# Layer stack with attention, convolution, PEER, mixture of experts, differential attention

A Trainium2 kernel in Tile, and a series of changes to it. Each change is traced through the code, then its result is given.

`Kern` keeps the 256 by 1024 activations in `self.x` as two blocks of 128 rows, and each phase adds to them or normalises them. Most weights arrive by DMA in tiles 2048 columns wide, are split into high and low `F32R` parts, and go through `mm3`, which issues three matmuls per product into PSUM tiles, many of them of tag `pm`. Where a normalised `self.x` enters `phase_e`, `transpose_affine` applies gain and bias to a transposed copy for the projections, and `affine_rows` applies them on gpsimd to `self.x` itself, which is the residual. `moe` gives each of 16 experts 64 places, and `moe_dense` stands under `tc.If(rv > 0)` for the case that an expert has more tokens. Tile derives the semaphores from each tile's reads and writes, and a tile waits for a slot of its tag before its first write.

## The inputs

The reference program's inputs, by name, type and shape:

~~~text
x: float32 [1, 256, 1024]
positions: int32 [1, 256]
norm_mix: float32 [1, 1024]
w_in: float32 [1, 1024, 9728]
conv_w: float32 [1, 3, 1024]
w_conv_out: float32 [1, 1024, 1024]
w_attn_out: float32 [1, 512, 1024]
gate_bias: float32 [1, 2, 1024]
w_out: float32 [1, 1024, 1024]
norm_ffn: float32 [1, 1024]
peer_w_query: float32 [1, 1024, 2048]
peer_sub_keys: float32 [1, 8, 2, 128, 128]
peer_down: float32 [1, 16384, 1024]
peer_up: float32 [1, 16384, 1024]
final_norm: float32 [1024]
a_w_pw1_2: float32 [1, 1024, 2048]
a_b_pw1_2: float32 [1, 2048]
a_w_dw_2: float32 [1, 31, 1024]
a_b_dw_2: float32 [1, 1024]
a_ln_g_2: float32 [1, 1024]
a_ln_b_2: float32 [1, 1024]
a_w_pw2_2: float32 [1, 1024, 1024]
a_b_pw2_2: float32 [1, 1024]
w_kv_2: float32 [1024, 2048]
b_w_q_2: float32 [1, 1024, 1024]
b_lambda_2: float32 [1, 4, 64]
b_subln_g_2: float32 [1, 128]
b_w_o_2: float32 [1, 1024, 1024]
rel_bias_2: float32 [32, 8]
ln_mix_g_2: float32 [2, 1024]
ln_mix_b_2: float32 [2, 1024]
ln_ffn_g_2: float32 [2, 1024]
ln_ffn_b_2: float32 [2, 1024]
router_w_2: float32 [1024, 16]
router_bias_2: float32 [16]
moe_w_gate_2: float32 [2, 16, 1024, 512]
moe_w_up_2: float32 [2, 16, 1024, 512]
moe_w_down_2: float32 [2, 16, 512, 1024]
~~~

## The kernel

This version passes the check below. Parts that the changes do not touch are left out, as marked.

~~~python
import math
from contextlib import ExitStack
import numpy as np
import concourse.bass as bass
import concourse.tile as tile
from concourse import mybir
F32 = mybir.dt.float32
F32R = mybir.dt.float32r
F16 = mybir.dt.float16
I32 = mybir.dt.int32
U32 = mybir.dt.uint32
AF = mybir.ActivationFunctionType
OP = mybir.AluOpType
AX = mybir.AxisListType
PSUM = bass.MemoryType.PSUM
DRAM = bass.MemoryType.DRAM
D = 1024
S = 256
NEG = -1.0e30
TWO_PI = 2.0 * math.pi
ALPHA = 4.0 ** 0.25
GATE_SCALE = 1024.0
LAMBDA_INIT = 0.8 - 0.6 * math.exp(-0.3)
def pack_t(w, n=512):
    K, N = w.shape
    a = w.reshape(K // 512, 4, 128, N // n, n).transpose(3, 0, 2, 1, 4)
    return np.ascontiguousarray(a).reshape(N // n, K // 512, 128, 4 * n)
def pack_w(w):
    K, N = w.shape
    a = w.reshape(K // 128, 128, N // 128, 128).transpose(2, 1, 0, 3)
    return np.ascontiguousarray(a).reshape(N // 128, 128, K)
def pairs(a, n=2):
    return a.reshape(a.shape[0] // n, n, 128, a.shape[2])
def interleave(a, b, w=256):
    n = a.shape[1] // w
    parts = []
    for i in range(n):
        parts += [a[:, i * w:(i + 1) * w], b[:, i * w:(i + 1) * w]]
    return np.concatenate(parts, axis=1)
def cols(v):
    return np.ascontiguousarray(np.asarray(v).reshape(-1, 128).T)
SP = {}
# ... lines 43 to 86 left out
def mask_consts():
    c = np.zeros((128, 3, 128), np.float32)
    c[:, 0] = np.arange(128)[:, None] < np.arange(128)[None, :]
    c[:, 1] = 1.0
    c[:, 2] = np.eye(128)[::-1]
    return c.reshape(128, 384)
def pack_e(w):
    L, E, K, N = w.shape
    a = w.reshape(L, E // 2, 2, 4, K // 512, 128, N).transpose(0, 1, 3, 5, 2, 4, 6)
    return np.ascontiguousarray(a).reshape(L, E // 2, 4, 128, 2048)
# ... lines 97 to 140 left out
class Kern:
    def __init__(self, tc, I, out, dbg=None):
        self.tc, self.nc, self.I, self.out, self.dbg = tc, tc.nc, I, out, dbg or {}
    def pool(self, es, name, bufs=1, space=None, **kw):
        a = dict(name=name, bufs=bufs, **kw)
        if space is not None:
            a["space"] = space
        return es.enter_context(self.tc.tile_pool(**a))
    def setup(self, es):
        nc = self.nc
        self.cst = self.pool(es, "cst")
        I = self.I
        self.x = self.cst.tile([128, 2, D], F32, name="x")
        for tt in range(2):
            (nc.sync, nc.scalar)[tt].dma_start(self.x[:, tt], I["x"][tt * 128:(tt + 1) * 128, :])
        self.con = self.cst.tile(list(I["consts"].shape), F32, name="con")
        nc.sync.dma_start(self.con, I["consts"])
        self.small = self.cst.tile(list(I["small"].shape), F32, name="small")
# ... lines 159 to 161 left out
        self.mhalf = self.cst.tile([128, 1], F32, name="mhalf")
        nc.vector.memset(self.mhalf, -0.5)
        self.ss = self.cst.tile([128, 2, 2], F32, name="ss")
    def new_xt(self, pool, tag):
        self.XH, self.XL = (pool.tile([128, 8, S], F32R, tag=tag, name=n) for n in ("XH", "XL"))
    def sp(self, name, j=0):
        at, n = SP[name]
        return self.small[:, at + j:at + j + 1]
    def squares(self, tt, n, junk=None):
        xs, ss = self.x[:, tt, n * 512:(n + 1) * 512], self.ss[:, tt, n:n + 1]
        if junk is not None:
            self.nc.vector.tensor_tensor_reduce(junk, xs, xs, 1.0, 0.0, OP.mult, OP.add, ss)
        else:
            junk = self.jk.tile([128, 512], F16, tag="junk", name="junk")
            self.last_sq = self.nc.scalar.activation(junk, xs, AF.Square, accum_out=ss)
    def rms_norm(self, sb, xn):
        nc = self.nc
        v = sb.tile([128, 2], F32, tag="rmsv", name="v")
        nc.vector.tensor_tensor(v, self.ss[:, :, 0], self.ss[:, :, 1], OP.add)
        nc.vector.tensor_scalar(v, v, 1.0 / D, 1e-6, op0=OP.mult, op1=OP.add)
        r = sb.tile([128, 2], F32, tag="rmsr", name="r")
# ... lines 183 to 187 left out
    def transpose_split(self, ps, xn, gain, tag=("pm",)):
        nc = self.nc
        for kp in range(4):
            p = ps.tile([128, 2, S], F32, tag=tag[kp % len(tag)], name="pt")
# ... lines 192 to 201 left out
    def split(self, src, hi, lo):
        self.nc.scalar.copy(hi, src)
        self.nc.vector.tensor_sub(lo, src, hi.bitcast(F32))
    def load(self, src, n=2048):
        raw = self.raw.tile([128, 2048], F32, tag="raw", name="raw")[:, :n]
# ... lines 207 to 211 left out
    def part(self, raw, at, eng=None):
        if self.ready:
            return self.ready.pop(0)
        hi = self.spl.tile([128, 512], F32R, tag="hi", name="hi")
        lo = self.spl.tile([128, 512], F32R, tag="lo", name="lo")
# ... lines 217 to 221 left out
    def parts_ahead(self, engs):
        raw = self.stream()
        self.st_n -= 1
        return [self.part(raw, 512 * n, eng) for n, eng in enumerate(engs)]
    def mm3(self, ps, sh, sl, mh, ml, start, stop):
        mm = self.nc.tensor.matmul
        mm(ps, sh, mh, start=start, stop=False)
        mm(ps, sh, ml, start=False, stop=False)
        mm(ps, sl, mh, start=False, stop=stop)
    def t_parts(self, acc, raw, at, xh, xl, k0, nk, last, eng=None, first=0):
        for j in range(nk):
            hi, lo = self.part(raw, at + j * 512, eng=eng[j % len(eng)] if eng else None)
            k = k0 + j
            for tt in range(2):
                t = slice(tt * 128, (tt + 1) * 128)
                self.mm3(acc[tt], xh[:, k, t], xl[:, k, t], hi, lo, start=k == first, stop=k == last)
# ... lines 238 to 251 left out
    def proj_t(self, ps, halves, xh, xl, tag="pm", eng=None):
        acc = [ps.tile([128, 512], F32, tag=tag, name="acc") for _ in range(2)]
        for j, src in enumerate(halves):
            self.t_parts(acc, self.load(src), 0, xh, xl, 4 * j, 4, 4 * len(halves) - 1, eng=eng)
        return acc
    def proj_w(self, ps, src, xh, xl, nk=8, tag="pm"):
        raw = self.load(src, nk * 256)
        acc = ps.tile([128, 2, S], F32, tag=tag, name="accw")
        for n in range(2):
            self.w_tile(acc[:, n], raw, n, xh, xl, nk)
        return acc
    def trig(self, sb):
        nc = self.nc
        pi = sb.tile([128, 2], I32, name="posi")
        nc.scalar.dma_start(pi, self.I["pos"])
        pf = sb.tile([128, 2], F32, name="posf")
        self.tc.keep_in_program_order(nc.vector.tensor_copy(pf, pi))
        ang = sb.tile([128, 2, 8], F32, name="ang")
# ... lines 270 to 276 left out
        for name, shift in (("sin", 0.0), ("cos", 0.25)):
            y = sb.tile([128, 2, 8], F32, name="y" + name)
            nc.vector.tensor_scalar(y, ang, 1.0 / TWO_PI, shift, op0=OP.mult, op1=OP.add)
            a = sb.tile([128, 2, 8], F32, name="a" + name)
            nc.vector.tensor_scalar(a, y, magic, None, op0=OP.add)
            n = sb.tile([128, 2, 8], F32, name="n" + name)
            nc.vector.tensor_scalar(n, a, magic, None, op0=OP.subtract)
            r = ang
            for j, c in enumerate((c1, c2, c3)):
                r2 = sb.tile([128, 2, 8], F32, name=f"r{j}{name}")
                nc.vector.scalar_tensor_tensor(r2, n, -c, r, op0=OP.mult, op1=OP.add)
                r = r2
            q = sb.tile([128, 2, 8], F32, name="q" + name)
            nc.vector.tensor_scalar(q, r, shift * TWO_PI, None, op0=OP.add)
            nc.vector.tensor_scalar(q, q, 3.1415925, -3.1415925, op0=OP.min, op1=OP.max)
            t = sb.tile([128, 2, 8], F32, name=name)
            self.tc.keep_in_program_order(nc.scalar.activation(t, q, AF.Sin))
            res.append(t)
        return res
    def rotary(self, sb, t, sin, cos):
        nc = self.nc
        for tt in range(2):
# ... lines 299 to 302 left out
            u = [sb.tile([128, 8, 8], F32, tag=f"rot{j}", name="rot", bufs=2) for j in range(4)]
# ... lines 304 to 309 left out
    def phase_a(self):
        nc, tc, I = self.nc, self.tc, self.I
        with ExitStack() as es:
# ... lines 313 to 315 left out
            self.zero = sb.tile([128, 128], F32, name="zero")
            nc.vector.memset(self.zero, 0.0)
            ps = self.pool(es, "a_ps", bufs=4, space=PSUM)
            pa = self.pool(es, "a_pa", bufs=1, space=PSUM)
            self.hold(ps, 0, src=self.zero)
            xn = sb.tile([128, 2, D], F32, tag="v", name="xn")
# ... lines 322 to 326 left out
            XH, XL = self.XH, self.XL
            mks = sb.tile([128, 768], F32, name="mks")
            nc.scalar.dma_start(mks, I["masks"])
            qT = sb.tile([128, 12, 2, S], F32, name="qT")
            for par in range(2):
                nc.gpsimd.memset(qT[64 - 64 * par:128 - 64 * par, :, par], 0.0)
            kT = sb.tile([128, 12, S], F32, name="kT")
            v = sb.tile([128, 2, 1536], F32, tag="v", name="v")
            def heads(c, t):
                for j2 in range(2):
                    p = ps.tile([128, 2, S], F32, tag="pm", name="pt")
                    for j in range(2):
                        for tt in range(2):
                            cc = (j2 * 2 + j) * 128
                            nc.tensor.transpose(p[:, j, tt * 128:(tt + 1) * 128], t[:, tt, cc:cc + 128], self.ident)
                    at = 4 * (c % 3) + 2 * j2
                    if c < 3:
                        for par in range(2):
                            r = slice(64 * par, 64 * par + 64)
                            nc.scalar.copy(qT[r, at:at + 2, par], p[r])
                    else:
                        nc.scalar.copy(kT[:, at:at + 2], p)
            t = None
            for c in range(9):
                acc = self.proj_t(ps, [I["w_qkv"][c, j] for j in range(2)], XH, XL,
                                  eng=(nc.gpsimd,) if c == 0 else None)
                if c == 0:
                    sin, cos = self.trig(sb)
# ... lines 355 to 360 left out
                t = wk.tile([128, 2, 512], F32, tag="qk", name="qk")
# ... lines 362 to 364 left out
            oH = sb.tile([128, 4, S], F32R, name="oH")
            oL = sb.tile([128, 4, S], F32R, name="oL")
            mk3 = mks.rearrange("p (g n) -> p g n", g=3)
            z = sb.tile([128, 8, S + 2], F32, name="z")
            nc.vector.memset(z[:, :, 0:2], 0.0)
            cv = sb.tile([128, 8, S], F32, name="cv")
            def scores(c, par):
                s = pa.tile([128, 1536], F32, tag="s", name="s")
                for g in range(3):
                    qh, kh = qT[:, 4 * g + c, par], kT[:, 4 * g + c]
                    nc.tensor.matmul(s[:, g * 128:g * 128 + 128], qh[:, 0:128], kh[:, 0:128], start=True, stop=True)
                    nc.tensor.matmul(s[:, 512 + g * 256:768 + g * 256], qh[:, 128:256], kh, start=True, stop=True)
                p = wk.tile([128, 1152], F32, tag="p", name="p")
                mx = wk.tile([128, 2], F32, tag="mx", name="mx")
                ll = wk.tile([128, 2], F32, tag="ll", name="ll")
                nc.vector.tensor_tensor_reduce(p[:, 0:384].rearrange("p (g n) -> p g n", g=3),
                                               s[:, 0:384].rearrange("p (g n) -> p g n", g=3), mk3[:, :, 128:256],
                                               0.125, -3.0e38, OP.add, OP.max, mx[:, 0:1])
                nc.vector.tensor_tensor_reduce(p[:, 384:1152], s[:, 512:1280], mks, 0.125, -3.0e38,
                                               OP.add, OP.max, mx[:, 1:2])
                nc.vector.tensor_scalar(mx, mx, -1.0, None, op0=OP.mult)
                for tt, w in enumerate((slice(0, 384), slice(384, 1152))):
                    nc.scalar.activation(p[:, w], p[:, w], AF.Exp, bias=mx[:, tt:tt + 1], accum_out=ll[:, tt:tt + 1])
                nc.vector.reciprocal(ll, ll)
                for tt, w in enumerate((slice(0, 384), slice(384, 1152))):
                    nc.vector.tensor_scalar(p[:, w], p[:, w], ll[:, tt:tt + 1], None, op0=OP.mult)
                return p
            def transposed(p):
                res = []
                for g in range(3):
                    pt = ps.tile([128, 384], F32, tag="pm", name="pT")
                    for j, a0 in enumerate((g * 128, 384 + g * 256, 512 + g * 256)):
                        nc.tensor.transpose(pt[:, j * 128:(j + 1) * 128], p[:, a0:a0 + 128], self.ident)
                    res.append(wk.tile([128, 384], F32, tag="pts", name="pts", bufs=6))
# ... lines 399 to 403 left out
            def values(c, pts):
                o = pa.tile([128, S], F32, tag="o", name="o")
# ... lines 406 to 415 left out
            def conv(n, cs=[]):
                acc = self.proj_w(ps, I["w_cx"][n], XH, XL)
                if n % 2 == 0:
                    cs[:] = [wk.tile([128, 2, S], F32, tag="cs", name="cs")]
# ... lines 420 to 435 left out
            bH = sb.tile([128, 8, S], F32R, name="bH")
            bL = sb.tile([128, 8, S], F32R, name="bL")
            for j in range(4):
                ab = self.proj_w(ps, I["w_b"][j], XH, XL)
                n2 = slice(2 * j, 2 * j + 2)
                bc = wk.tile([128, 2, S], F32, tag="cs", name="bc")
                nc.vector.tensor_tensor(bc, ab, cv[:, n2], OP.mult)
                self.split(bc, bH[:, n2], bL[:, n2])
            mer = sb.tile([128, 8, S], F32, tag="cv", name="mer")
            for j in range(4):
                n2 = slice(2 * j, 2 * j + 2)
                ag = self.proj_w(ps, I["w_gc"][2 * j], XH, XL)
                sg = wk.tile([128, 2, S], F32, tag="sg", name="sg")
# ... lines 449 to 452 left out
            mH = sb.tile([128, 8, S], F32R, tag="qT", name="mH")
            mL = sb.tile([128, 8, S], F32R, tag="kT", name="mL")
            for j in range(4):
                n2 = slice(2 * j, 2 * j + 2)
                ag = self.proj_w(ps, I["w_ga"][j], XH, XL)
                sg = wk.tile([128, 2, S], F32, tag="sg", name="sg")
# ... lines 459 to 461 left out
                t = wk.tile([128, 2, S], F32, tag="cs", name="t")
# ... lines 463 to 472 left out
    def norm_in(self, sb, ps, gain, tag):
        xn = sb.tile([128, 2, D], F32, tag="xn", name="xn")
        self.rms_norm(sb, xn)
        self.transpose_split(ps, xn, gain, tag=tag)
    def peer_down_block(self, b):
        nc = self.nc
        if b % 2 == 0:
            self.dn_raw = self.raw.tile([128, 2048], F32, tag="raw", name="dn")
            nc.sync.dma_start(self.dn_raw, self.I["peer_dn"][b // 2])
        a = self.psA.tile([128, S], F32, tag="A", name="A")
        for hf in range(2):
            src = self.dn_raw[:, (b % 2) * 1024 + hf * 512:(b % 2) * 1024 + hf * 512 + 512]
            hi = self.sps.tile([128, 512], F32R, tag="hi", name="dhi")
            lo = self.sps.tile([128, 512], F32R, tag="lo", name="dlo")
# ... lines 487 to 495 left out
        else:
            g = self.gap.tile([128, S], F32, tag="gA", name="gA")
        nc.scalar.activation(g, a, AF.Gelu)
        return g
    def peer_up_block(self, b, g, G, acc):
        nc = self.nc
        if b % 2 == 0:
            self.up_raw = self.raw.tile([128, 2048], F32, tag="raw", name="up")
            nc.sync.dma_start(self.up_raw, self.I["peer_up"][b // 2])
        h = self.hp.tile([128, S], F32, tag="h", name="h")
        hh = self.hp.tile([128, S], F32R, tag="hh", name="hh")
        hl = self.hp.tile([128, S], F32R, tag="hl", name="hl")
# ... lines 508 to 511 left out
        for nh in range(2):
            src = self.up_raw[:, (b % 2) * 1024 + nh * 512:(b % 2) * 1024 + nh * 512 + 512]
            hi = self.sps.tile([128, 512], F32R, tag="hi", name="uhi")
            lo = self.sps.tile([128, 512], F32R, tag="lo", name="ulo")
# ... lines 516 to 526 left out
    def peer_route(self, sb, psQ, psG, i1T, i2T, gT):
        nc, I = self.nc, self.I
        sk = sb.tile([128, 16, 128], F32, name="sk")
        nc.scalar.dma_start(sk, I["sub_keys"])
        eg = sb.tile([128, 2, 8, 16], F32, name="eg")
        ii = [sb.tile([128, 2, 128], F32, name=f"i{j}") for j in range(2)]
        io = sb.tile([128, 16], F16, name="io")
        nc.vector.tensor_copy(io, self.con[:, 268:284])
        tvs = []
        for c in range(8):
            raw = self.raw.tile([128, 2048], F32, tag="raw", name="qraw")
            nc.sync.dma_start(raw.rearrange("p (a n) -> p a n", a=2), I["w_qry"][c].rearrange("a p n -> p a n"))
            acc = psQ.tile([128, 2, S], F32, tag="q", name="q")
            for n in range(2):
                self.w_tile(acc[:, n], raw, n, self.XH, self.XL, eng=(nc.gpsimd, (nc.gpsimd, nc.vector)[n]))
            qT = sb.tile([128, 2, S], F32, tag="qT", name="qT", bufs=2)
            nc.scalar.copy(qT, acc)
            if c % 4 == 0:
                tv = sb.tile([128, 2, 4, 2, 16], F32, tag="tv", name="tv", bufs=2)
                ti = sb.tile([128, 2, 4, 2, 16], U32, tag="ti", name="ti", bufs=2)
                tvs.append((tv, ti))
            s = psQ.tile([128, 2, 2, 128], F32, tag="s", name="s")
# ... lines 549 to 552 left out
            for tt in range(2):
                for j in range(2):
                    w = sb.tile([128, 128], F32, tag="w", name="w", bufs=2)
                    self.top16(sb, s[:, tt, j], 128, tv[:, tt, c % 4, j], ti[:, tt, c % 4, j], w)
        for h0 in (0, 4):
            tv, ti = tvs[h0 // 4]
            tf = sb.tile([128, 2, 4, 2, 16], F16, tag="tf", name="tf", bufs=2)
            nc.vector.tensor_copy(tf, ti)
            for tt in range(2):
                one, two = tv[:, tt, :, 0], tv[:, tt, :, 1]
                cs = sb.tile([128, 4, 112], F32, tag="cs", name="cs", bufs=2)
# ... lines 564 to 567 left out
                bs = sb.tile([128, 4, 16], F32, tag="bs", name="bs", bufs=2)
                bp = sb.tile([128, 4, 16], U32, tag="bp", name="bp", bufs=2)
                for h in range(4):
                    w = sb.tile([128, 112], F32, tag="w2", name="w2", bufs=2)
# ... lines 572 to 574 left out
                n64 = lambda name, dt=F32: sb.tile([128, 64], dt, tag=name, name=name, bufs=2)
# ... lines 576 to 588 left out
                for j in range(2):
                    u = sb.tile([128, 64, 16], F16, tag="eq", name="eq", bufs=2)
# ... lines 591 to 601 left out
                sm = sb.tile([128, 4], F32, tag="sm", name="sm", bufs=2)
# ... lines 603 to 606 left out
        for src, dst in ((ii[0], i1T), (ii[1], i2T), (eg2, None)):
            p = psG.tile([128, S], F32, tag="G", name="pt")
# ... lines 609 to 613 left out
            r = sb.tile([128, S], F32, name="gr")
# ... lines 615 to 617 left out
    def peer_gates(self, dst, hf, t0, i1T, i2T, gT, psG):
        nc = self.nc
        U = self.ohp.tile([128, 2, 128, 4], F16, tag="U", name="U")
        E = self.ohp.tile([128, 2, 64, 4], F16, tag="E", name="E")
        V = self.ohp.tile([128, 2, 2, 64, 4], F16, tag="V", name="V")
# ... lines 623 to 631 left out
        p = psG.tile([128, 8, 64], F32, tag="G", name="pG")
# ... lines 633 to 639 left out
    def phase_b(self):
        nc, tc, I = self.nc, self.tc, self.I
        LR, LA, LS = 32, 40, 14
        self.pace = [n + 1 for n in range(16)]
        self.on_pool = lambda b: b < 36
        with ExitStack() as es:
# ... lines 646 to 651 left out
            i1T = sm.tile([128, S], F16, name="i1T")
            i2T = sm.tile([128, S], F16, name="i2T")
            gT = sm.tile([128, 2, S], F16, name="gT")
            self.io4 = sm.tile([128, 128, 4], F16, name="io4")
# ... lines 656 to 658 left out
            xd = self.pool(es, "b_xd", space=DRAM).tile([2, 128, D], F32, name="xd")
            def downs(n):
                while len(done) < min(n, 128):
                    done.append(self.peer_down_block(len(done)))
# ... lines 663 to 677 left out
            gd = self.pool(es, "b_gd", space=DRAM).tile([16, 128, 1024], F32, name="gd")
            G = [gp.tile([128, 16, 32, 16], F32, name=f"G{q}") for q in range(2)]
            acc = [[psU.tile([128, 512], F32, name=f"u{tt}{nh}") for nh in range(2)] for tt in range(2)]
# ... lines 681 to 685 left out
            for b in range(128):
# ... lines 687 to 696 left out
                if later and b >= 10:
                    t0 = later.pop(0)
                    if t0 % 16 == 0:
                        st = gs.tile([128, 64, 16], F32, tag="st", name="st")
# ... lines 701 to 709 left out
    def rows(self, g, name, eng):
        t = self.room([128, 2, D], name)
        r = self.I["rows"]
        eng.dma_start(t, bass.AP(tensor=r.tensor, offset=r.offset + g * D, ap=[[0, 128], [D, 2], [1, D]]))
        return t
    def start_stream(self, pools, free):
        self.st_pools, self.st_free, self.st_kept = pools, free, 0
        self.st_q, self.st_t, self.st_a, self.st_n, self.st_rel, self.st_held = [], [], [], 0, 0, {}
    def slot(self, shape, dt, name, of=None):
        a = self.st_free.pop(self.st_free.index(of) if of in self.st_free else 0)
        return self.st_pools[a].tile(shape, dt, tag="wt", name=name), a
    def room(self, shape, name, dt=F32):
        t, a = self.slot(shape, dt, name, 1)
        self.st_kept = max(0, self.st_kept - 1)
        self.st_held[name] = a
        return t
    def free(self, *names):
        self.st_free += [self.st_held.pop(n) for n in names]
    def fill(self, n=None):
        while self.st_rel < self.st_n:
            self.st_free.append(self.st_a[self.st_rel])
            self.st_rel += 1
        end = len(self.st_q) if n is None else self.st_n + n
        while len(self.st_t) < end and len(self.st_free) > self.st_kept:
            t, a = self.slot([128, 2048], F32, "wt")
            self.st_a.append(a)
# ... lines 736 to 739 left out
            elif len(src.shape) == 3:
                self.nc.sync.dma_start(t.rearrange("p (a n) -> p a n", a=2), src.rearrange("a p n -> p a n"))
            else:
                self.nc.sync.dma_start(t, src)
            self.st_t.append(t)
    def stream(self):
        self.fill()
        self.st_n += 1
        return self.st_t[self.st_n - 1]
    def s_proj_w(self, ps, xh, xl, engs=None, late=0):
        raw = self.stream()
        acc = ps.tile([128, 2, S], F32, tag="pm", name="accw")
        for n in range(2):
            self.w_tile(acc[:, n], raw, n, xh, xl, eng=engs or (self.nc.vector, self.nc.gpsimd), late=n < late)
        return acc
    def s_proj_t(self, ps, xh, xl):
        acc = [ps.tile([128, 512], F32, tag="pm", name="acc") for _ in range(2)]
        for j in range(2):
            self.t_parts(acc, self.stream(), 0, xh, xl, 4 * j, 4, 7, eng=(self.nc.vector, self.nc.gpsimd))
        return acc
    def hold(self, ps, n, tag="pm", src=None):
        t = ps.tile([128, 128], F32, tag=tag, name="hold")
        src = self.ident if src is None else src
        for _ in range(n):
            self.tc.keep_in_program_order(self.nc.tensor.matmul(t, src, src, start=True, stop=True))
    def ln_stats(self, sb):
        n = {}
        for name, w in (("st", 12), ("mv", 2)):
            n[name] = sb.tile([128, 2, w], F32, tag="ln" + name, name=name, bufs=1)
        return n["st"].rearrange("p t (a b) -> p t a b", a=2), n["mv"]
    def ln_rstd(self, sb, stats, eps=1e-5):
        nc = self.nc
        st, mv = stats
        v = sb.tile([128, 2], F32, tag="lnv", name="lnv", bufs=1)
        r = sb.tile([128, 2], F32, tag="lnr", name="lnr", bufs=1)
# ... lines 775 to 779 left out
    def ln_hat(self, sb, dst, parts, stats=None, eps=1e-5):
        nc = self.nc
        if stats is None:
            stats = self.ln_stats(sb)
            for tt in range(2):
# ... lines 785 to 787 left out
        m = sb.tile([128, 1], F32, tag="lnm", name="lnm", bufs=1)
# ... lines 789 to 793 left out
    def halves(self, x):
        return [[x[:, tt, 0:512], x[:, tt, 512:1024]] for tt in range(2)]
    def warm(self, sb, dep, fn):
        t = sb.tile([128, 1], F32, tag="warm", name="warm")
        self.nc.scalar.activation(t, dep, fn)
    def affine_rows(self, gb, steps):
        nc = self.nc
        for n in steps:
            tt, j = n // 2, n % 2
            self.tc.keep_in_program_order(
                nc.gpsimd.tensor_tensor(self.x[:, tt], self.x[:, tt], gb[:, j], (OP.mult, OP.add)[j]))
    def transpose_affine(self, ps, g, b, XT, split):
        nc = self.nc
        for kp in range(4):
            p = ps.tile([128, 2, S], F32, tag="pm", name="pt")
            for k2 in range(2):
                k = 2 * kp + k2
                for tt in range(2):
                    nc.tensor.transpose(p[:, k2, tt * 128:(tt + 1) * 128],
                                        self.x[:, tt, k * 128:(k + 1) * 128], self.ident)
            for k2 in range(2):
                k = 2 * kp + k2
                if k2 and not split:
                    nc.scalar.activation(XT[:, k], p[:, k2], AF.Identity, bias=self.sp(b, k), scale=self.sp(g, k))
                    continue
                self.last_v = nc.vector.tensor_scalar(XT[:, k], p[:, k2], self.sp(g, k), self.sp(b, k),
                                                      op0=OP.mult, op1=OP.add)
                if split:
                    self.last_hi = nc.scalar.activation(self.XH[:, k], p[:, k2], AF.Identity, bias=self.sp(b, k), scale=self.sp(g, k))
                    (nc.gpsimd if k < 6 else nc.vector).tensor_tensor(self.XL[:, k], XT[:, k], self.XH[:, k].bitcast(F32), OP.subtract)
    def phase_c(self):
        nc, I = self.nc, self.I
        with ExitStack() as es:
# ... lines 827 to 852 left out
            gl = sb.tile([128, 8, S + 30], F32, name="gl")
# ... lines 854 to 857 left out
            for j in range(4):
# ... lines 859 to 861 left out
                sg = wk.tile([128, 2, S], F32, tag="sg", name="sg")
# ... lines 863 to 876 left out
            dw = [ps.tile([128, S], F32, tag="pm", name="dw") for _ in on_t]
            for i in range(31):
# ... lines 879 to 881 left out
                else:
                    tap = wk.tile([128, S], F32, tag="tap", name="tap", bufs=4)
# ... lines 884 to 904 left out
            yt = [pt_.tile([128, 512], F32, name=f"yt{i}") for i in range(4)]
# ... lines 906 to 912 left out
            SH = sb.tile([128, 8, S], F32R, tag="gl", name="SH")
            SL = sb.tile([128, 8, S], F32R, name="SL")
            for kp in range(4):
                p = ps.tile([128, 2, S], F32, tag="pm", name="pt")
                k2s = slice(2 * kp, 2 * kp + 2)
                for k2 in range(2):
                    k = 2 * kp + k2
                    for tt in range(2):
                        nc.tensor.transpose(p[:, k2, tt * 128:(tt + 1) * 128],
                                            yh[:, tt, k * 128:(k + 1) * 128], self.ident)
                    nc.scalar.activation(y[:, k], p[:, k2], AF.Silu, bias=self.sp("a_ln_b", k), scale=self.sp("a_ln_g", k))
                self.split(y[:, k2s], SH[:, k2s], SL[:, k2s])
            self.free("fb", "y", "xn")
            stats = self.ln_stats(sb)
            for n in range(2):
                acc = self.s_proj_t(ps, SH, SL)
                for tt in range(2):
                    xs = self.x[:, tt, n * 512:(n + 1) * 512]
                    nc.vector.tensor_add(xs, acc[tt], xs)
                    nc.vector.bn_stats(stats[0][:, tt, n], xs)
            self.hold(ps, 16)
            self.ln_hat(sb, self.x, self.halves(self.x), stats)
    def moe(self, l):
        nc, tc, I = self.nc, self.tc, self.I
        g, b = f"lm_g{l}", f"lm_b{l}"
        with ExitStack() as es:
# ... lines 939 to 942 left out
            XT = sb.tile([128, 8, S], F32, tag="XT", name="XT")
            self.transpose_affine(ps, g, b, XT, False)
            HH = sb.tile([128, 2, D], F32R, name="HH")
            HL = sb.tile([128, 2, D], F32R, name="HL")
            for tt in range(2):
                nc.scalar.copy(HH[:, tt], self.x[:, tt])
                nc.gpsimd.tensor_tensor(HL[:, tt], self.x[:, tt], HH[:, tt].bitcast(F32), OP.subtract)
            lg = ps.tile([128, S], F32, tag="pm", name="lg")
            for k in range(8):
                q = slice(32 * (k % 4), 32 * (k % 4) + 32)
                nc.tensor.matmul(lg[q], self.rw[:, 32 * k:32 * k + 32], XT[:, k], start=k < 4, stop=k >= 4)
            lgs = sb.tile([128, S], F32, name="lgs")
            nc.vector.tensor_copy(lgs[:, 0:128], lg[:, 0:128])
            nc.scalar.copy(lgs[:, 128:256], lg[:, 128:256])
            al = ps.tile([128, 2, 16], F32, tag="pm", name="al")
            for tt in range(2):
                nc.tensor.matmul(al[:, tt], lgs[:, tt * 128:(tt + 1) * 128], self.con[:, 284:300], start=True, stop=True)
            self.hold(ps, 24)
            aff = sb.tile([128, 2, 16], F32, name="aff")
            nc.scalar.activation(aff, al, AF.Sigmoid)
            rb = sb.tile([128, 16], F32, name="rb")
            r = I["r_bias"]
            nc.scalar.dma_start(rb, bass.AP(tensor=r.tensor, offset=r.offset, ap=[[0, 128], [1, 16]]))
            sel = sb.tile([128, 8, 4], F32, name="sel")
            sel2 = sel.rearrange("p (t g) e -> p t (g e)", t=2)
            nc.vector.tensor_add(sel2, aff, rb[:, None, :].to_broadcast([128, 2, 16]))
            pr2 = sb.tile([128, 8, 6], F32, name="pr2")
# ... lines 970 to 972 left out
            gs = sb.tile([128, 2, 4], F32, name="gs")
            nc.vector.tensor_reduce(gs.rearrange("p t g -> p (t g)"), pr2, AX.X, OP.max)
            gm = sb.tile([128, 2], F32, name="gm")
            nc.vector.tensor_reduce(gm, gs, AX.X, OP.max)
            gm2 = sb.tile([128, 2], F32, name="gm2")
# ... lines 978 to 984 left out
            tv = sb.tile([128, 2, 8], F32, name="tv")
            ti = sb.tile([128, 2, 8], U32, name="ti")
# ... lines 987 to 989 left out
            M = sb.tile([128, 2, 16], F32, name="M")
            M2 = sb.tile([128, 2, 16], F32, name="M2")
# ... lines 992 to 995 left out
            pp = ps.tile([128, 2, 16], F32, tag="pm", name="pp")
            nc.tensor.matmul(pp, self.tri[:, 0:128], M, start=True, stop=False)
            nc.tensor.matmul(pp[:, 1], self.tri[:, 128:256], M[:, 0], start=False, stop=True)
            pm = sb.tile([128, 2, 16], F32, name="pm_")
            nc.vector.scalar_tensor_tensor(pm, pp, 1.0, M, op0=OP.add, op1=OP.mult)
            P = {}
            def places(q):
                P[q] = wk.tile([128, 2, 4, 64], F32R, tag="P", name="P")
# ... lines 1004 to 1007 left out
            def gather(q):
                XE = sb.tile([128, 8, S], F32, tag="XE", name="XE")
                for k in range(8):
                    p = ps.tile([128, S], F32, tag="pm", name="xe")
# ... lines 1012 to 1024 left out
            gt = sb.tile([128, 2, 16], F32, name="gt")
            ws = sb.tile([128, 2], F32, name="ws")
            top = sb.tile([128, 1], F32, name="top")
# ... lines 1028 to 1033 left out
            co = [[pc.tile([128, 512], F32, name=f"co{tt}{nh}") for nh in range(2)] for tt in range(2)]
            for pr in range(8):
# ... lines 1036 to 1045 left out
                if pr % 2 == 0 and pr:
                    XE, _ = gather(pr // 2)
# ... lines 1048 to 1055 left out
                for w in range(2):
                    acc = ps.tile([128, 512], F32, tag="pm", name="gu")
# ... lines 1058 to 1065 left out
                if pr == 0:
                    tp = ps.tile([128, 128], F32, tag="pm", name="tp")
                    nc.tensor.transpose(tp, top.to_broadcast([128, 128]), self.ident)
                    over = sb.tile([128, 1], F32, name="over")
                    nc.vector.tensor_reduce(over, tp, AX.X, OP.max)
                    ovi = sb.tile([128, 1], I32, name="ovi")
                    nc.vector.tensor_scalar(ovi, over, 64.5, None, op0=OP.is_gt)
                    keep = sb.tile([128, 1], F32, name="keep")
                    nc.vector.tensor_scalar(keep, over, 64.5, 1.0 / ALPHA, op0=OP.is_lt, op1=OP.mult)
                if pr % 2 == 0:
                    PT = wk.tile([128, 2, S], F32R, tag="PT", name="PT")
                    p = ps.tile([128, 2, S], F32, tag="pm", name="pt")
                    pg = ps.tile([128, 2, 2], F32, tag="pm", name="pg")
# ... lines 1079 to 1085 left out
                    gsl = wk.tile([128, 2], F32, tag="gsl", name="gsl")
# ... lines 1087 to 1089 left out
                h = wk.tile([128, 512], F32, tag="h", name="h")
                nc.scalar.activation(h, hs[0], AF.Silu)
                nc.vector.tensor_tensor(h, hs[1], h, OP.mult)
                p = ps.tile([128, 4, 128], F32, tag="pm", name="pt")
                for f in range(4):
                    nc.tensor.transpose(p[:, f], h[:, f * 128:(f + 1) * 128], self.ident)
                hT = wk.tile([128, 4, 128], F32, tag="hT", name="hT")
                nc.scalar.copy(hT, p)
                yy = [ps.tile([128, 512], F32, tag="pm", name="yy") for _ in range(2)]
# ... lines 1099 to 1105 left out
                for nh in range(2):
                    yh = wk.tile([128, 512], F32R, tag="y", name="yh", bufs=3)
                    yl = wk.tile([128, 512], F32R, tag="y", name="yl", bufs=3)
# ... lines 1109 to 1119 left out
            if l == 0:
                self.hold(ps, 18)
                self.ln_hat(sb, self.x, co, stats, eps)
            else:
                self.finish(sb, co, stats, gb, eps)
    def moe_dense(self, l, ovi, XT, gt, wk, ps):
        nc, tc, I = self.nc, self.tc, self.I
        rv = nc.values_load(ovi[0:1, 0:1], min_val=0, max_val=1)
        with tc.If(rv > 0):
            nc.vector.tensor_scalar(gt, gt, 1.0 / ALPHA, None, op0=OP.mult)
            YT = self.x.rearrange("p t (k s) -> p (t k) s", s=S)
            nc.vector.memset(YT, 0.0)
            for e in range(16):
                hts = []
                for tt in range(2):
                    t = slice(tt * 128, (tt + 1) * 128)
                    hs = []
                    for w in ("m_gate", "m_up"):
                        acc = ps.tile([128, 512], F32, tag="pm", name="dacc")
                        for k in range(8):
                            wb = wk.tile([128, 512], F32, tag="h", name="wb")
                            at = 1024 * (e % 2) + 512 * (k % 2)
                            nc.sync.dma_start(wb, I[w][l, e // 2, k // 2][:, at:at + 512])
                            nc.tensor.matmul(acc, XT[:, k, t], wb, start=k == 0, stop=k == 7)
                        hs.append(acc)
                    h = wk.tile([128, 512], F32, tag="y", name="dh", bufs=3)
                    nc.scalar.activation(h, hs[0], AF.Silu)
                    nc.vector.scalar_tensor_tensor(h, hs[1], gt[:, tt, e:e + 1], h, op0=OP.mult, op1=OP.mult)
                    p = ps.tile([128, 4, 128], F32, tag="pm", name="dpt")
                    for f in range(4):
                        nc.tensor.transpose(p[:, f], h[:, f * 128:(f + 1) * 128], self.ident)
                    hT = wk.tile([128, 4, 128], F32, tag=("hT", "P")[tt], name="dhT")
                    nc.scalar.copy(hT, p)
                    hts.append(hT)
                for nh in range(2):
                    accs = [ps.tile([128, 2, S], F32, tag="pm", name="dy") for _ in range(2)]
                    for f in range(4):
                        wb = wk.tile([128, 512], F32, tag="y", name="wd", bufs=3)
                        at = 1024 * (e % 2) + 512 * nh
                        nc.sync.dma_start(wb, I["m_down"][l, e // 2, f][:, at:at + 512])
                        for k in range(4):
                            for tt in range(2):
                                nc.tensor.matmul(accs[k // 2][:, k % 2, tt * 128:(tt + 1) * 128],
                                                 wb[:, k * 128:(k + 1) * 128], hts[tt][:, f], start=f == 0, stop=f == 3)
# ... lines 1164 to 1167 left out
    def early(self, sb, ps, tag):
        nc, I = self.nc, self.I
        self.lam = self.cst.tile([128, 1], F32, name="lam")
        self.sln = self.cst.tile([128, 1], F32, name="sln")
        lp = sb.tile([128, 2, 2, 64], F32, name="lp")
        r = I["lam"]
        nc.scalar.dma_start(lp, bass.AP(tensor=r.tensor, offset=r.offset, ap=[[0, 128], [1, 256]]))
        pr = sb.tile([128, 2, 64], F32, name="pr")
        keep = self.tc.keep_in_program_order
        keep(nc.vector.tensor_tensor(pr, lp[:, :, 0], lp[:, :, 1], OP.mult))
        sm = sb.tile([128, 2], F32, tag="esm", name="esm")
        nc.vector.tensor_reduce(sm, pr, AX.X, OP.add)
        keep(nc.scalar.activation(sm, sm, AF.Exp))
        nc.vector.tensor_sub(self.lam, sm[:, 0:1], sm[:, 1:2])
        nc.vector.tensor_scalar(self.lam, self.lam, LAMBDA_INIT, None, op0=OP.add)
        nc.vector.tensor_scalar(self.sln, self.sp("subln"), 1.0 - LAMBDA_INIT, None, op0=OP.mult)
        t5 = sb.tile([32, 384], F32, name="t5")
        nc.scalar.dma_start(t5, I["t5"][0:32, :])
        ng = sb.tile([8, 384], F32, name="ng")
        nc.scalar.dma_start(ng, I["t5"][32:40, :])
        rb = sb.tile([32, 8], F32, tag="erb", name="erb")
        nc.scalar.dma_start(rb, I["rel_bias"])
        f = ps.tile([8, 384], F32, tag=tag, name="f")
        keep(nc.tensor.matmul(f, rb, t5, start=True, stop=True))
        fs = sb.tile([8, 384], F32, name="fs")
        nc.vector.scalar_tensor_tensor(fs, f, 8.0, ng, op0=OP.mult, op1=OP.add)
        nc.scalar.dma_start(self.fd, fs)
    def phase_e(self):
        nc, I = self.nc, self.I
        with ExitStack() as es:
# ... lines 1198 to 1204 left out
            XT = sb.tile([128, 8, S], F32, tag="xt", name="XT")
            ready = self.parts_ahead((nc.gpsimd, nc.vector))
            self.transpose_affine(ps, "lf_g0", "lf_b0", XT, True)
            self.ready = ready
            for z in range(2):
                for par in range(2):
                    self.tc.keep_in_program_order(
                        nc.gpsimd.memset(qz[64 - 64 * par:128 - 64 * par, z, :, par], 0.0))
            kT = self.room([128, 8, S], "kT")
            gb = self.rows(4, "gb", nc.sync)
            for j in range(2):
                for h in range(2):
                    with ExitStack() as first:
                        if j + h == 0:
                            first.enter_context(self.tc.issue_after(self.last_hi.ins))
                            first.enter_context(self.tc.issue_after(self.last_v.ins))
                        acc = self.s_proj_w(ps, self.XH, self.XL, late=1 if j + h == 0 else 0)
                    nc.scalar.copy(kT[:, 4 * j + 2 * h:4 * j + 2 * h + 2], acc)
            hk = sb.tile([128, 8, S], F32, tag="xt", name="hk")
            nc.scalar.dma_start(hk, bass.AP(tensor=self.fd.tensor, offset=self.fd.offset, ap=[[1, 128], [384, 8], [1, S]]))
            bt = self.room([128, 8, S], "bt")
            for j in range(4):
                p = ps.tile([128, 2, S], F32, tag="pm", name="pb")
                nc.tensor.matmul(p, self.tri[:, 256:384], hk[:, 2 * j:2 * j + 2], start=True, stop=True)
                nc.scalar.copy(bt[:, 2 * j:2 * j + 2], p)
            v = sb.tile([128, 2, D], F32, name="v")
# ... lines 1231 to 1234 left out
            oT_h = sb.tile([128, 8, S], F32R, tag="xt", name="oTh")
            oT_l = sb.tile([128, 8, S], F32R, name="oTl")
            spans = ((0, 128, 128), (128, 384, 0))
            pos = {}
            def queries(a):
                acc = self.s_proj_w(ps, self.XH, self.XL)
                if a == 3:
                    self.free("XH", "XL")
                for par in range(2):
                    r = slice(64 * par, 64 * par + 64)
                    nc.scalar.copy(qz[r, a % 2, :, par], acc[r])
            def scores(h):
                a, par = h // 2, h % 2
                pm, c = [], wk.tile([128, 2, 2], F32, tag="c", name="c")
                for m in range(2):
                    kh, qh = kT[:, 4 * m + a], qz[:, a % 2, m, par]
                    s = pa.tile([128, 384], F32, tag="s", name="s", bufs=2)
                    nc.tensor.matmul(s[:, 0:128], qh[:, 0:128], kh[:, 0:128], start=True, stop=True)
                    nc.tensor.matmul(s[:, 128:384], qh[:, 128:256], kh, start=True, stop=True)
                    p = wk.tile([128, 384], F32, tag=f"p{m}", name="p", bufs=2 + m)
                    mx = wk.tile([128, 2], F32, tag=f"mx{m}", name="mx")
                    for tt, (a0, a1, m0) in enumerate(spans):
                        nc.vector.tensor_tensor_reduce(p[:, a0:a1], s[:, a0:a1], bt[:, h, m0:], 0.125, -3.0e38,
                                                       OP.add, OP.max, mx[:, tt:tt + 1])
                    nc.vector.tensor_scalar(mx, mx, -1.0, None, op0=OP.mult)
                    for tt, (a0, a1, m0) in enumerate(spans):
                        nc.scalar.activation(p[:, a0:a1], p[:, a0:a1], AF.Exp, bias=mx[:, tt:tt + 1],
                                             accum_out=c[:, m, tt:tt + 1])
                    pm.append(p)
                nc.vector.reciprocal(c, c)
                nc.vector.tensor_scalar(c[:, 1], c[:, 1], self.lam, -1.0, op0=OP.mult, op1=OP.mult)
                for tt, (a0, a1, m0) in enumerate(spans):
                    nc.vector.tensor_scalar(pm[1][:, a0:a1], pm[1][:, a0:a1], c[:, 1, tt:tt + 1], None, op0=OP.mult)
                    nc.vector.scalar_tensor_tensor(pm[0][:, a0:a1], pm[0][:, a0:a1], c[:, 0, tt:tt + 1],
                                                   pm[1][:, a0:a1], op0=OP.mult, op1=OP.add)
                return pm[0]
            def values(h, p):
                a, par = h // 2, h % 2
                if par == 0:
                    pos[a] = pa.tile([128, 2, 2, 128], F32, tag="po", name="po")
                po = pos[a]
                pt = pa.tile([128, 384], F32, tag="pT", name="pT")
                for j in range(3):
                    nc.tensor.transpose(pt[:, j * 128:(j + 1) * 128], p[:, j * 128:(j + 1) * 128], self.ident)
                pts = wk.tile([128, 384], F32, tag="p1", name="pts", bufs=3)
                nc.scalar.copy(pts, pt)
                vh = [v[:, tt, h * 128:(h + 1) * 128] for tt in range(2)]
                nc.tensor.matmul(po[:, 0, par], pts[:, 0:128], vh[0], start=True, stop=True)
                nc.tensor.matmul(po[:, 1, par], pts[:, 128:256], vh[0], start=True, stop=False)
                nc.tensor.matmul(po[:, 1, par], pts[:, 256:384], vh[1], start=False, stop=True)
            def norm(a):
                on = wk.tile([128, 4, 128], F32, tag="on", name="on", bufs=1)
                po4 = pos[a].rearrange("p t h d -> p (t h) d")
                nc.scalar.activation(on, po4, AF.Square)
                rr = wk.tile([128, 4], F32, tag="rr", name="rr")
# ... lines 1290 to 1293 left out
                p = ps.tile([128, 2, S], F32, tag="pm", name="pt")
                for j in range(2):
                    for tt in range(2):
                        nc.tensor.transpose(p[:, j, tt * 128:(tt + 1) * 128], on[:, 2 * tt + j], self.ident)
                hs = slice(2 * a, 2 * a + 2)
                nc.scalar.activation(oT_h[:, hs], p, AF.Copy, scale=self.sln)
                nc.vector.scalar_tensor_tensor(oT_l[:, hs], p, self.sln, oT_h[:, hs].bitcast(F32),
                                               op0=OP.mult, op1=OP.subtract)
            def product(kh, n):
                acc = [ps.tile([128, 512], F32, tag="pm", name="acc") for _ in range(2)]
# ... lines 1304 to 1308 left out
            for a in range(4):
                p = [scores(2 * a + par) for par in range(2)]
                if a < 2:
                    self.affine_rows(gb, (2 * a, 2 * a + 1))
                if a == 1:
                    self.free("gb")
                if a < 3:
                    queries(a + 1)
                else:
                    self.free("qz", "kT", "bt")
                    product(0, 0)
                if a:
# ... lines 1321 to 1326 left out
            for n in range(2):
                product(1, n)
                for tt in range(2):
                    nc.vector.bn_stats(stats[0][:, tt, n], self.x[:, tt, n * 512:(n + 1) * 512])
            self.hold(ps, 16)
            self.ln_hat(sb, self.x, self.halves(self.x), stats)
    def finish(self, sb, parts, stats, gb, eps):
        nc = self.nc
        keep = self.tc.keep_in_program_order
        mv, r = self.ln_rstd(sb, stats, eps)
        h = [(tt, j, slice(j * 512, (j + 1) * 512)) for tt in range(2) for j in range(2)]
        for i in range(6):
            if i < 4:
                tt, j, n = h[i]
                nc.vector.scalar_tensor_tensor(self.x[:, tt, n], parts[tt][j], mv[:, tt, 0:1], gb[:, 0, n],
                                               op0=OP.subtract, op1=OP.mult)
            if i >= 2:
                tt, j, n = h[i - 2]
                keep(nc.vector.scalar_tensor_tensor(self.x[:, tt, n], self.x[:, tt, n], r[:, tt:tt + 1],
                                                    gb[:, 1, n], op0=OP.mult, op1=OP.add))
                (nc.sync, nc.scalar)[j].dma_start(self.out[tt * 128:(tt + 1) * 128, n], self.x[:, tt, n])
    def second(self, start):
        I = self.I
        with ExitStack() as es:
# ... lines 1351 to 1353 left out
            self.tri = hp.tile([128, 384], F32, name="tri")
            self.nc.scalar.dma_start(self.tri, I["tri"])
            self.rw = hp.tile([128, 256], F32, name="rw")
# ... lines 1357 to 1370 left out
            self.moe(1)
    def dump(self, name, t):
        if name in self.dbg:
            for tt in range(2):
                self.nc.sync.dma_start(self.dbg[name][tt * 128:(tt + 1) * 128, :], t[:, tt])
def emit(tc, I, out, dbg=None, start="A", stop="E"):
    with ExitStack() as es:
        k = Kern(tc, I, out, dbg)
        k.setup(es)
        k.fd = k.pool(es, "dram", space=DRAM).tile([8, 384], F32, name="fd")
# ... lines 1381 to 1398 left out
def kernel(**inputs):
# ... lines 1400 to 1403 left out
    I = {n[3:]: nc.dram_tensor(n, a.shape, mybir.dt.from_np(a.dtype), kind="ExternalInput").ap()
         for n, a in arrays.items()}
    out = nc.dram_tensor("out_0_dram", (S, D), F32, kind="ExternalOutput").ap()
# ... lines 1407 to 1411 left out
~~~

## The check

Each version is built for the chip and then run in the instruction-level simulator with its race detector on. The run must end, and the outputs must be finite and agree with the reference within bounds. A version can fail by a data race (a PSUM bank conflict among them), a semaphore race, a deadlock, NaN or inf, wrong values, a read of memory that it has not written, or a refusal by the build. The simulator fills memory that was never written with NaN and refuses most reads of bytes that still belong to an earlier tile. Tile gives a tile its slot at its first write; tiles of one tag take their slots in the order in which the code first writes them, while other ready work may be reordered; a deadlock over slots is found when the kernel is built.

## Change 1, to the kernel above

~~~diff
--- before.py
+++ after.py
@@ -1220,6 +1220,7 @@
                             first.enter_context(self.tc.issue_after(self.last_v.ins))
                         acc = self.s_proj_w(ps, self.XH, self.XL, late=1 if j + h == 0 else 0)
                     nc.scalar.copy(kT[:, 4 * j + 2 * h:4 * j + 2 * h + 2], acc)
+                self.affine_rows(gb, (j,))
             hk = sb.tile([128, 8, S], F32, tag="xt", name="hk")
             nc.scalar.dma_start(hk, bass.AP(tensor=self.fd.tensor, offset=self.fd.offset, ap=[[1, 128], [384, 8], [1, S]]))
             bt = self.room([128, 8, S], "bt")
~~~

The change adds a call of `affine_rows(gb, (j,))` at the end of each pass of the `kT` loop in `phase_e` and leaves the calls in the `scores` loop in place. Two things are to be checked: whether the transposes in `transpose_affine` have read `self.x` before the added gpsimd writes, and whether each row block of `self.x` receives its gain and its bias exactly once.

`transpose_affine(ps, "lf_g0", "lf_b0", XT, True)` is called before the `kT` loop and issues 4 x 2 x 2 = 16 transposes that read `self.x`. The added calls come later in the code and write `self.x[:, tt]` on gpsimd. `self.x` is a tile, so Tile records this write-after-read, and each gpsimd write waits for the transposes of its block. `gb` is also loaded before the loop. The first place holds.

In `affine_rows`, step `n` has `tt, j = n // 2, n % 2`: steps 0 and 1 multiply and then add on `self.x[:, 0]`, steps 2 and 3 on `self.x[:, 1]`. The added calls run step 0 at `j` = 0 and step 1 at `j` = 1, which completes rows 0 to 127. The `scores` loop still calls `self.affine_rows(gb, (2 * a, 2 * a + 1))` for `a < 2`: steps 0 and 1 again, then 2 and 3.

Rows 128 to 255 receive x·g + b. Rows 0 to 127 receive (x·g + b)·g + b, so half of the residual carries wrong values.

Verdict: it gives wrong values.

Result: the version gave wrong values.

~~~text
output 0 (1, 256, 1024): relative error 2.372e-02 (under 2e-2 is asked for); farthest at (0, 17, 177): 0.40372806787490845 for 1.1210249662399292
~~~

## Change 2, to the kernel above

This one passes the check and is taken as given; a later change starts from it.

~~~diff
--- before.py
+++ after.py
@@ -313,11 +313,8 @@
             sb = self.pool(es, "a_sb")
             self.spl = self.pool(es, "a_spl", bufs=4)
             wk = self.pool(es, "a_wk", bufs=2)
-            self.zero = sb.tile([128, 128], F32, name="zero")
-            nc.vector.memset(self.zero, 0.0)
             ps = self.pool(es, "a_ps", bufs=4, space=PSUM)
             pa = self.pool(es, "a_pa", bufs=1, space=PSUM)
-            self.hold(ps, 0, src=self.zero)
             xn = sb.tile([128, 2, D], F32, tag="v", name="xn")
             for n in range(2):
                 self.squares(0, n)
~~~

## Change 3, on top of change 2

~~~diff
--- before.py
+++ after.py
@@ -754,11 +754,10 @@
         for j in range(2):
             self.t_parts(acc, self.stream(), 0, xh, xl, 4 * j, 4, 7, eng=(self.nc.vector, self.nc.gpsimd))
         return acc
-    def hold(self, ps, n, tag="pm", src=None):
+    def hold(self, ps, n, tag="pm"):
         t = ps.tile([128, 128], F32, tag=tag, name="hold")
-        src = self.ident if src is None else src
         for _ in range(n):
-            self.tc.keep_in_program_order(self.nc.tensor.matmul(t, src, src, start=True, stop=True))
+            self.tc.keep_in_program_order(self.nc.tensor.matmul(t, self.ident, self.ident, start=True, stop=True))
     def ln_stats(self, sb):
         n = {}
         for name, w in (("st", 12), ("mv", 2)):
@@ -1157,7 +1156,8 @@
                         for k in range(4):
                             for tt in range(2):
                                 nc.tensor.matmul(accs[k // 2][:, k % 2, tt * 128:(tt + 1) * 128],
-                                                 wb[:, k * 128:(k + 1) * 128], hts[tt][:, f], start=f == 0, stop=f == 3)
+                                                 wb[:, k * 128:(k + 1) * 128], hts[tt][:, f],
+                                                 start=f + k % 2 + tt == 0, stop=f == 3 and k % 2 + tt == 2)
                     for j in range(2):
                         n = slice(4 * nh + 2 * j, 4 * nh + 2 * j + 2)
                         nc.vector.tensor_add(YT[:, n], YT[:, n], accs[j])
~~~

The change drops the `src` parameter of `hold`, and in `moe_dense` sets `start` only on the first and `stop` only on the last matmul into each `accs` tile. Two things are to be checked: whether every remaining call of `hold` does without `src`, and whether each block of an `accs` bank overwrites at `f == 0` and accumulates afterwards with that single `start`.

The printed calls are `self.hold(ps, 16)` in `phase_c` and `phase_e`, and `self.hold(ps, 24)` and `self.hold(ps, 18)` in `moe`. Each passes a pool and a count. In the version it starts from, the call with `src=self.zero` is already absent, and `src` of None becomes `self.ident`. The new body names `self.ident` for both operands, so these calls issue the same matmuls.

Each `accs` tile is [128, 2, S] in F32: 2 x 256 x 4 = 2048 bytes, one bank, in four blocks of 128 columns. For each `f` it receives four matmuls, 16 in all. `start=f + k % 2 + tt == 0` is true once per tile, at its first matmul: `k` = 0 for `accs[0]`, `k` = 2 for `accs[1]`.

The PSUM page of the Trainium skill says that such a matmul clears the written bits of the whole bank in the quadrants it writes, here all four. Tile keeps these matmuls into the same bank of a tile in the order of the code, so this matmul stays ahead of the other fifteen. The other three blocks therefore overwrite at `f == 0` and set their bits. For `f` = 1 to 3 every block finds its bits set and adds, and no second `start` clears them. All four terms are summed.

Verdict: it passes the check.

Result: the version passed the check.

## Change 4, to the kernel above

~~~diff
--- before.py
+++ after.py
@@ -1232,6 +1232,9 @@
                 acc = self.s_proj_t(ps, self.XH, self.XL)
                 for tt in range(2):
                     nc.scalar.copy(v[:, tt, n * 512:(n + 1) * 512], acc[tt])
+                self.affine_rows(gb, (2 + n,))
+            self.free("gb")
+            self.dump("xf0", self.x)
             oT_h = sb.tile([128, 8, S], F32R, tag="xt", name="oTh")
             oT_l = sb.tile([128, 8, S], F32R, name="oTl")
             spans = ((0, 128, 128), (128, 384, 0))
@@ -1308,10 +1311,6 @@
             queries(0)
             for a in range(4):
                 p = [scores(2 * a + par) for par in range(2)]
-                if a < 2:
-                    self.affine_rows(gb, (2 * a, 2 * a + 1))
-                if a == 1:
-                    self.free("gb")
                 if a < 3:
                     queries(a + 1)
                 else:
~~~

The change calls `affine_rows(gb, (2 + n,))` in the `v` loop, frees `gb` after that loop, adds a dump of `self.x`, and removes the calls and the free from the `scores` loop. Two things are to be checked: whether `gb`'s slot is refilled only after its last read, and whether both row blocks of `self.x` still receive gain and bias before `product` adds to them.

`gb` is filled by `self.rows(4, "gb", nc.sync)` before the `kT` loop. The added calls read it on gpsimd at `n` = 0 and `n` = 1, and `self.free("gb")` follows both; the diff removes the two lines of the `scores` loop that named it. `free` moves the pool index from `st_held` to `st_free`. A later `wt` tile of that pool waits for the release of `gb`, which depends on every access to it. The slot is refilled only after its last read.

In `affine_rows`, `tt, j = n // 2, n % 2`. The added calls pass 2 + 0 and 2 + 1: step 2 multiplies `self.x[:, 1]` by `gb[:, 0]`, and step 3 adds `gb[:, 1]` to it. Rows 128 to 255 are complete.

Steps 0 and 1, which serve `self.x[:, 0]`, came only from `self.affine_rows(gb, (2 * a, 2 * a + 1))` at `a` = 0, and that call is removed. The `kT` loop holds no such call. Rows 0 to 127 reach `product` as the bare normalised values, without gain or bias, so their residual is wrong.

Verdict: it gives wrong values.

Result: the version gave wrong values.

~~~text
output 0 (1, 256, 1024): relative error 2.558e-02 (under 2e-2 is asked for); farthest at (0, 75, 362): -0.33417466282844543 for 0.3695787489414215
~~~
